# A change to a kernel

A Trainium2 kernel in raw Bass. Each change is traced through the code before it is run; then its result is given, and at the end why.

## The inputs

From the reference program:

~~~python
D_MODEL = 1024
BATCH = 1
SEQ = 512
DEPTH = 2
N_HEADS = 16
N_KV_HEADS = 2
HEAD_DIM = 64
GROUP = N_HEADS // N_KV_HEADS
ROT_DIM = HEAD_DIM // 4
ROPE_THETA = 500000.0
WINDOW = 128
BLOCK = 128
CONV_CH = D_MODEL // 2
CONV_WIDTH = 31
D_FF = -(-(8 * D_MODEL) // (3 * 256)) * 256
EPS = 1e-6
Q_W = N_HEADS * HEAD_DIM
KV_W = N_KV_HEADS * HEAD_DIM
IN_W = Q_W + 2 * KV_W + 2 * CONV_CH + 2 * D_MODEL
SPLITS = tuple(int(s) for s in np.cumsum([Q_W, KV_W, KV_W, CONV_CH, CONV_CH, D_MODEL])[:])
DEPTH_2 = 1
EXPAND = 2
D_MIX = EXPAND * D_MODEL
D_SSD = D_MIX // 2
D_SB = D_MIX - D_SSD
N_SSD_HEADS = D_SSD // HEAD_DIM
N_SB_HEADS = D_SB // HEAD_DIM
SSD_GROUPS = 2
SSD_STATE = 128
CONV_WIDTH_2 = 4
D_CONV = D_SSD + 2 * SSD_GROUPS * SSD_STATE
SSD_CHUNK = 128
SB_BLOCK = 128
D_FF_2 = -(-8 * D_MODEL // (3 * 256)) * 256
N_MOD = 6
IN_SPLITS = [int(s) for s in np.cumsum([D_SSD, D_CONV, N_SSD_HEADS, D_SB, D_SB])]
D_IN_PROJ = IN_SPLITS[-1] + D_SB
def setup_inputs(seed=0):
    out = dict(first_inputs(seed))
    for name, value in second_inputs(seed + 1).items():
        if name != "x":
            out[name + "_2"] = value
    return out
def setup_inputs(seed=0):
    import zlib
    import numpy as np
    out = dict(_drawn_inputs(seed))
    spreads = {}
    factors = {'norm_mix': 4.391,
     'q_norm': 8.0,
     'k_norm': 8.0,
     'sinks': 8.0,
     'conv_b': 2.93,
     'conv_ln_g': 5.027,
     'conv_ln_b': 5.571,
     'norm_ffn': 2.827,
     'b_ada_2': 5.878,
     'norm1_w_2': 8.0,
     'conv_b_2': 64.0,
     'd_skip_2': 200.0,
     'ssd_norm_w_2': 173.07,
     'q_norm_w_2': 80.627,
     'k_norm_w_2': 86.918,
     'norm2_w_2': 22.727}
    for name, (base, spread) in spreads.items():
        noise = np.random.default_rng([zlib.crc32(name.encode()), seed]).standard_normal(out[name].shape)
        drawn = base * np.exp(spread * noise) if base else spread * noise
        out[name] = __import__('jax').numpy.asarray(drawn.astype(out[name].dtype))
    for name, factor in factors.items():
        out[name] = (out[name] * factor).astype(out[name].dtype)
    return out
~~~

## The kernel

This version passes the check below. Parts that the changes do not touch are left out, as marked.

~~~python
import concourse.bass as bass
from concourse import mybir
from contextlib import ExitStack
F32, F32R, BF16, I32 = mybir.dt.float32, mybir.dt.float32r, mybir.dt.bfloat16, mybir.dt.int32
ACT, ALU = mybir.ActivationFunctionType, mybir.AluOpType
AX = mybir.AxisListType
P, T, D = 128, 512, 1024
KT = D // P
BLK = T // P
DEPTH = 2
HD, NH = 64, 16
FT = 22
# ... lines 13 to 15 left out
RW, RR = 4, 2
# ... lines 17 to 22 left out
    at, out = 0, {}
# ... lines 24 to 27 left out
LAYER_PARAMS, LAYER_COLS = columns([("norm_mix", KT), ("norm_ffn", KT), ("qk_gain", 9), ("sink", NH),
# ... lines 29 to 31 left out
                                ("conv_b", XT), ("dt_bias", 1), ("a_log", 1), ("d_skip", KT), ("ssd_norm", KT),
                                ("q_gain", 1), ("k_gain", 1)])
# ... lines 34 to 40 stand in the diff
            return on.enter_context(nc.sbuf_tensor(name, shape, dt))
        def stage(name):
            return ctx.enter_context(nc.semaphore(name))
        x = sb("x", [P, KT, T])
        with ExitStack() as region:
# ... lines 46 to 50 left out
        tmp = sb("tmp", [P, 6, T])
        par, cst = sb("par", [P, N_PARAMS]), sb("cst", [P, N_CONSTS])
# ... lines 53 to 59 stand in the diff
        small = sb("small", [P, 3])
        eps, q_gain, neg_a = small[:, 0:1], small[:, 1:2], small[:, 2:3]
        neg_sink = sb("neg_sink", [P, NH])
# ... lines 63 to 66 left out
        with ExitStack() as region:
# ... lines 68 to 86 left out
        with ExitStack() as region:
# ... lines 88 to 92 left out
            with ExitStack() as before_heads:
# ... lines 94 to 97 left out
                to_end, whole = sb("to_end", [P, BLK, NH], F32, before_heads), sb("whole", [P, BLK, NH], F32, before_heads)
            sb("under_v2", [P, BLK, D], F32, region)
            acs_t = sb("acs_t", [P, T], F32, region)
# ... lines 101 to 108 stand in the diff
            v2 = sb("v2", [P, BLK, D], F32, region)
            ls1 = sb("ls1", [P, 1280], F32, region)
        bank = ctx.enter_context(nc.psum_tensor("bank", [P, 8, T], F32))
# ... lines 112 to 126 left out
        sq_ready, sq_used = stage("sq_ready"), stage("sq_used")
        root_ready, rstd_ready = stage("root_ready"), stage("rstd_ready")
# ... lines 129 to 141 left out
        act_linked, dve_linked = stage("act_linked"), stage("dve_linked")
# ... lines 143 to 148 left out
        cb_ready, cb_out, bn_turned, bn_out = (stage(n) for n in ("cb_ready", "cb_out", "bn_turned", "bn_out"))
        xs_turned, xg_ready, xd_ready, state_ready, state_out = (stage(n) for n in ("xs_turned", "xg_ready", "xd_ready", "state_ready", "state_out"))
# ... lines 151 to 160 stand in the diff
        conv_summed, ln_summed = stage("conv_summed"), stage("ln_summed")
        rms_spread, scaled = stage("rms_spread"), stage("scaled")
# ... lines 163 to 166 left out
        ssd_added = stage("ssd_added")
        def par_l(l, name, j=0, n=1):
            at = l * LAYER_COLS + LAYER_PARAMS[name][0] + j
            return par[:, at:at + n]
        def par_m(name, j=0, n=1, rows=P):
            at = DEPTH * LAYER_COLS + MIX_PARAMS[name][0] + j
            return par[0:rows, at:at + n]
        def cst_of(name):
            at, n = CONSTS[name]
            return cst[:, at:at + n]
# ... lines 177 to 183 stand in the diff
        M_SWAP = [11, 14, 17, 19, 21, 23, 25, 27]
        EARLY_GATES = 3
        CO_FROM = 16 - EARLY_GATES
        ROOTS = 5
        KSUM, QSUM = 4, 16
        CB, MB, SB, RB = C_BLOCK2, DEPTH * M_LAYER, DEPTH * SQ_LAYER, ROOTS * DEPTH
        M_XBC, M_DT, M_Z, M_SQ, M_OUT = 0, 12, 13, 21, 37
        S_NORM1, S_SSD, S_HEADS, S_NORM2 = 0, 8, 16, 32
# ... lines 192 to 196 left out
        PAIRS = NH // 2
        def ssd_tile_after(t, i):
            n = SSD_FIRST * KT + SSD_STEP * t + i + 1
            return n // KT - 1 if n % KT == 0 else None
        v_tmp = [root, rstd]
# ... lines 202 to 207 stand in the diff
        @block.sync
        def _(sp):
            sp.dma_start(par[:, :], params).then_inc(params_in, 16)
            sp.dma_start(raw[:, 0, :], stream[0]).then_inc(raw_in[0], 16)
            first = CONSTS["keep"][0]
            sp.dma_start(cst[:, 0:first], consts[:, 0:first]).then_inc(consts_in, 16)
            sp.dma_start(raw[:, 1, :], stream[1]).then_inc(raw_in[1], 16)
            sp.dma_start(cst[:, first:], consts[:, first:]).then_inc(tables_in, 16)
            sp.dma_start(tmp[:, 4:6, :].rearrange("p a t -> p (a t)")[:, 0:5 * P], masks).then_inc(masks_in, 16)
            passes = (N_CHUNKS - RR) // RR
            with sp.Fori(0, passes) as i:
                for s in range(RR):
                    sp.wait_ge(lo_ready, i * RR + (s + 1))
                    sp.dma_start(raw[:, s, :], stream[bass.ds(i * RR + (s + RR), 1)].rearrange("a p n -> p (a n)")).then_inc(raw_in[s], 16)
            for c in range((passes + 1) * RR, N_CHUNKS):
                sp.wait_ge(lo_ready, c - RR + 1)
                sp.dma_start(raw[:, c % RR, :], stream[c]).then_inc(raw_in[c % RR], 16)
            for t in range(KT):
                sp.wait_ge(x_new, XN + 8 + t + 1)
                sp.dma_start(out_t[:, t, :], x[:, t, :]).then_inc(stored, 16)
            sp.wait_ge(stored, 16 * KT)
        @block.gpsimd
        def _(pool):
# ... lines 231 to 246 left out
            def tap(l, j):
# ... lines 248 to 255 left out
                if j == TAPS - 1:
                    pool.wait_ge(pool_linked, added)
                    nc.gpsimd.tensor_scalar(acc, acc, 0.5, par_l(l, "conv_b"), ALU.mult, ALU.add).then_inc(pool_conv, 1)
# ... lines 259 to 274 left out
        def _(act):
            links = [0]
            def link(instruction):
                links[0] += 1
                instruction.then_inc(act_linked, 1)
                act.wait_ge(act_linked, links[0])
# ... lines 281 to 291 left out
            def square(item, src):
                if item >= 2:
                    act.wait_ge(sq_used, item - 1)
                af(tmp[:, item % 2, :], src, ACT.Square).then_inc(sq_ready, 1)
            def root_of(item, dst, src, mean):
                act.wait_ge(sq_used, item)
                af(dst, src, ACT.Sqrt, bias=eps[0:src.shape[0], :], scale=mean).then_inc(root_ready, 1)
            def root_of_sum(n):
                act.wait_ge(sum_ready, n)
                if n <= N1:
                    af(root[:, :], bank[:, 4, :], ACT.Sqrt, bias=eps[:, :], scale=1.0 / D).then_inc(root_ready, 1)
                else:
                    af(rms[:, :], bank[:, 4, 0:BLK], ACT.Sqrt, bias=eps[:, :], scale=1.0 / D).then_inc(root_ready, 1)
            for j in range(4):
                act.dma_start(x[:, 2 * j:2 * j + 2, :], x_t[:, 2 * j:2 * j + 2, :]).then_inc(x_in[j], 16)
# ... lines 307 to 310 left out
            for l in range(DEPTH):
                c0, m0, s0 = l * C_LAYER, l * M_LAYER, l * SQ_LAYER
                for t in range(KT):
# ... lines 314 to 318 left out
                    af(hh[:, t, :], x[:, t, :], ACT.Copy, scale=par_l(l, "norm_mix", t)).then_inc(hh_ready, 1)
# ... lines 320 to 322 left out
                for t in range(CT):
                    round_chunk(c0 + C_U + 2 * t + RW)
                    act.wait_ge(lin_free, m0 + M_U + 2 * t + 1)
                    af(tmp[:, 2 + t % 2, :], tmp[:, 2 + t % 2, :], ACT.Tanh, scale=0.5).then_inc(half_tanh, 1)
# ... lines 327 to 339 left out
                act.wait_ge(sq_used, s0 + SQ_QK + 9)
                for n in range(BLK):
                    last = af(q_root[:, n * NH:n * NH + NH], bank[:, 4, QSUM + n * NH:QSUM + n * NH + NH], ACT.Sqrt, bias=q_floor[:, n:n + 1])
                last.then_inc(root_ready, 1)
                def gate(g):
# ... lines 345 to 347 left out
                    af(th[:, 1 - g // 8, g % 8, :], tmp[:, 2 + g % 2, :], ACT.Tanh, scale=0.5).then_inc(gate_tanh, 1)
# ... lines 349 to 351 left out
                def exps(g):
# ... lines 353 to 358 left out
                    for i in range(4):
                        kv, at = i // 2, n * NH + 2 * (2 * j + i % 2) + i // 2
                        af(prob[:, g % 2, i, lo:], bank[:, b + kv, (i % 2) * 2 * P + lo:(i % 2 + 1) * 2 * P], ACT.Exp,
                           bias=neg_max[:, g % 2, i:i + 1], scale=q_scale[:, at:at + 1], accum_out=den[:, g % 2, i:i + 1])
                    act.wait_ge(max_ready, 2 * (16 * l + g) + 2)
                    af(sink_exp[:, g % 2, :], sink_arg[:, g % 2, :], ACT.Exp).then_inc(exp_ready, 1)
                def merged_hi(m):
                    act.wait_ge(merged, KT * l + m + 1)
                    af(mh[:, m, :], tmp[:, 4 + m % 2, :], ACT.Copy, scale=0.5).then_inc(mh_ready, 1)
# ... lines 368 to 371 left out
                for g in range(16):
# ... lines 373 to 385 left out
                    if g == 9:
                        act.wait_ge(var_out, l + 1)
                        af(root[:, :], tmp[:, 5, :], ACT.Sqrt).then_inc(root_ready, 1)
                    if g == 11:
                        for t in range(CT):
                            act.wait_ge(conv_normed, CT * l + t + 1)
                            af(conv[:, t, :], conv[:, t, :], ACT.Silu, bias=par_l(l, "ln_b", t), scale=par_l(l, "ln_g", t)).then_inc(silu_ready, 1)
# ... lines 393 to 409 left out
                for t in range(KT):
# ... lines 411 to 414 left out
                    af(hh[:, t, :], x[:, t, :], ACT.Copy, scale=par_l(l, "norm_ffn", t)).then_inc(hh_ready, 1)
# ... lines 416 to 427 left out
                def load_ada(a):
                    if a >= 2:
                        act.wait_ge(ada_used, 24 * l + a - 1)
                    act.dma_start(ada_w[:, a % 2, :], ada[24 * l + a]).then_inc(ada_in[a % 2], 16)
# ... lines 432 to 438 left out
            def scaled_tiles(nu, shift):
                n = nu - N1
                def scale(t):
# ... lines 442 to 444 left out
                    af(tmp[:, 4 + t % 2, :], tmp[:, 2 + t % 2, :], ACT.Identity,
                       bias=mod[:, shift + t:shift + t + 1], scale=mod_gain[:, n, t:t + 1]).then_inc(scaled, 1)
# ... lines 447 to 460 left out
            for i in range(XT):
# ... lines 462 to 464 left out
                af(xc[:, i, :], xc[:, i, :], ACT.Silu, bias=par_m("conv_b", i)).then_inc(xc_ready, 1)
# ... lines 466 to 469 left out
            af(acs_t[:, :], acs_t[:, :], ACT.Ln, bias=1.0).then_inc(dt_log, 1)
# ... lines 471 to 484 left out
            def copy_v(t):
                act.wait_ge(used, CB + B_V + t + 1)
                if t >= 2:
                    act.wait_ge(v2_turned, t - 1)
                af(v_tmp[t % 2][:, :], bank[:, 6, :], ACT.Copy).then_inc(v2_copied, 1)
                round_chunk(CB + B_V + t + RW)
            def put_v(t):
                act.wait_ge(v2_turned, t + 1)
                af(v2[:, :, t * P:t * P + P], bank[:, 7, :].rearrange("p (a b) -> p a b", a=BLK), ACT.Copy).then_inc(v2_out, 1)
            for t in range(KT):
# ... lines 495 to 502 left out
                if t:
# ... lines 504 to 507 left out
                    square(SB + S_SSD + t - 1, z[:, t - 1, :])
            copy_v(KT - 1)
            act.wait_ge(y_out, KT)
            square(SB + S_SSD + KT - 1, z[:, KT - 1, :])
            put_v(KT - 1)
# ... lines 513 to 530 stand in the diff
            def heads_out(t):
                act.wait_ge(o_ready, t + 1)
                af(hh[:, t, :], bank[:, 7, :], ACT.Copy).then_inc(oh_ready, 1)
            for t in range(PAIRS):
                for e in range(2):
                    act.wait_ge(abs_ready, 2 * t + e + 1)
                    af(log1p[e], log1p[e], ACT.Exp, scale=-1.0).then_inc(log_exp, 1)
                for e in range(2):
                    act.wait_ge(log_exp, 2 * t + e + 1)
                    af(log1p[e], log1p[e], ACT.Ln, bias=1.0).then_inc(log1p_ready, 1)
# ... lines 541 to 573 left out
        def _(dve):
            links = [0]
            tt, ts, stt = nc.vector.tensor_tensor, nc.vector.tensor_scalar, nc.vector.scalar_tensor_tensor
            roots = [0]
            def link(instruction):
                links[0] += 1
                instruction.then_inc(dve_linked, 1)
                dve.wait_ge(dve_linked, links[0])
            def invert(dst, src):
                roots[0] += 1
                dve.wait_ge(root_ready, roots[0])
                nc.vector.reciprocal(dst, src).then_inc(rstd_ready, 1)
                dve.wait_ge(rstd_ready, roots[0])
            def add_square(item, t):
# ... lines 588 to 590 left out
                if t == 1:
                    tt(root[:, :], tmp[:, item % 2, :], tmp[:, 1 - item % 2, :], ALU.add).then_inc(sq_used, 2)
                else:
                    dve.wait_ge(sq_used, item + t)
                    tt(root[:, :], root[:, :], tmp[:, (item + t) % 2, :], ALU.add).then_inc(sq_used, 1)
            nc.vector.memset(eps[:, :], EPS).then_inc(eps_ready, 1)
            dve.wait_ge(params_in, 16)
            for l in range(DEPTH):
                c0, m0 = l * C_LAYER, l * M_LAYER
                def gained_rest(nu, t, gain):
                    dve.wait_ge(hh_ready, 8 * nu + t + 1)
                    stt(hl[:, t, :], x[:, t, :], gain, hh[:, t, :].bitcast(F32), ALU.mult, ALU.subtract).then_inc(hl_ready, 1)
# ... lines 603 to 606 left out
                def modulation():
                    dve.wait_ge(mod_sum, l + 1)
                    tt(mod[:, 24 * l:24 * l + 24], bank[:, 0, 0:24], par_m("b_ada", 24 * l, 24), ALU.add).then_inc(mod_ready, 1)
# ... lines 610 to 624 left out
                def taps(n):
                    for t, j in own[tapped[0]:tapped[0] + n]:
# ... lines 627 to 631 left out
                        if j == TAPS - 1:
                            ts(conv[:, t, :], acc, 0.5, par_l(l, "conv_b", t), ALU.mult, ALU.add).then_inc(conv_ready, 1)
                    tapped[0] += n
                for t in range(CT):
# ... lines 636 to 639 left out
                    tt(tmp[:, 2 + t % 2, :], bank[:, ma % 4, :], rstd[:, :], ALU.mult).then_inc(lin_free, 1)
# ... lines 641 to 646 left out
                    tt(tmp[:, 5, :], bank[:, (ma + 1) % 4, :], rstd[:, :], ALU.mult).then_inc(lin_free, 1)
                    dve.wait_ge(half_tanh, CT * l + t + 1)
                    dve.wait_ge(lin_free, m0 + ma + 2)
                    stt(glu[:, t, TAPS - 1:], tmp[:, 2 + t % 2, :], 1.0, tmp[:, 5, :], ALU.add, ALU.mult).then_inc(glu_ready, 1)
# ... lines 651 to 653 left out
                tt(k[:, :], bank[:, M_K % 4, :], rstd[:, :], ALU.mult).then_inc(lin_free, 1)
# ... lines 655 to 660 left out
                for t in range(KT):
# ... lines 662 to 664 left out
                    gain = par_l(l, "qk_gain", 1 + t)
                    stt(tmp[:, 4 + t % 2, :], bank[:, M_Q[t] % 4, :], gain, sin, ALU.mult, ALU.mult)
                    stt(q[:, t, :], bank[:, M_Q[t] % 4, :], gain, cos, ALU.mult, ALU.mult).then_inc(lin_free, 1)
                    if t:
                        turned_q(t - 1)
                    if t == 1:
                        invert(k_rstd[:, :], k_root[:, :])
                        nc.vector.tensor_copy(tmp[:, 2, :].rearrange("p (a b) -> p a b", b=HD), k_rstd[:, :].unsqueeze(2).to_broadcast([P, 2 * BLK, HD])).then_inc(k_wide, 1)
                        dve.wait_ge(k_spread, l + 1)
                        dve.wait_ge(lin_free, m0 + M_K + 1)
                        stt(k[:, :], k[:, :], par_l(l, "qk_gain", 0), bank[:, M_KSPREAD % 4, :], ALU.mult, ALU.mult).then_inc(lin_free, 1)
                    if t == 2:
# ... lines 677 to 679 left out
                        tt(k[:, :], k[:, :], tmp[:, 3, :], ALU.add).then_inc(k_ready, 1)
                    taps(TAPS_Q[t])
                dve.wait_ge(used, c0 + C_V + 1)
                tt(v_t[:, :], bank[:, M_V % 4, :], rstd[:, :], ALU.mult).then_inc(lin_free, 1)
                turned_q(KT - 1)
                taps(5)
                def gate(g, b):
# ... lines 687 to 689 left out
                    tt(tmp[:, 2 + g % 2, :], bank[:, b, :], rstd[:, :], ALU.mult).then_inc(gate_free, 1)
# ... lines 691 to 700 left out
                def maxima(g):
# ... lines 702 to 711 left out
                    tt(pairs_of(sink_arg[:, s, :]), of_heads(par_l(l, "sink", 0, NH)), pairs_of(neg_max[:, s, :]), ALU.add).then_inc(max_ready, 1)
# ... lines 713 to 806 left out
                for t in range(KT):
                    dve.wait_ge(used, c0 + C_WO + t + 1)
                    tt(x[:, t, :], x[:, t, :], bank[:, t % 4, :], ALU.add).then_inc(x_new, 1)
# ... lines 810 to 816 left out
                with dve.Fori(0, FT // 2) as i:
                    for p in range(2):
# ... lines 819 to 822 left out
                        tt(tmp[:, 2 + p, :], bank[:, b, :], rstd[:, :], ALU.mult).then_inc(lin_free, 1)
                        dve.wait_ge(used, i * 4 + (cg + 2 * p + 2))
                        tt(tmp[:, 4 + p, :], bank[:, b + 1, :] if b < 3 else bank[:, 0, :], rstd[:, :], ALU.mult).then_inc(lin_free, 1)
# ... lines 826 to 831 left out
                for a in range(24):
                    j, kk = a // KT, a % KT
                    dve.wait_ge(ada_in[a % 2], 16 * (12 * l + a // 2 + 1))
                    w, c_k, acc = ada_w[:, a % 2, :], cond[:, kk:kk + 1], ada_acc[:, j, :]
                    if kk:
                        stt(acc, w, c_k, acc, ALU.mult, ALU.add).then_inc(ada_used, 1)
# ... lines 838 to 840 left out
                for t in range(KT):
# ... lines 842 to 845 left out
                    tt(x[:, t, :], x[:, t, :], bank[:, t, :], ALU.add).then_inc(x_new, 1)
# ... lines 847 to 856 left out
            def scaled_tiles(nu, shift, half):
                n = nu - N1
                link(stt(mod_gain[:, n, :], mod[:, shift + 8:shift + 16], 1.0, par_m(half, 0, KT), ALU.add, ALU.mult))
                ts(q_gain[:, :], par_m("q_gain"), HD ** -0.5, None, ALU.mult).then_inc(mod_ready, 1)
# ... lines 861 to 888 left out
            ts(dt_t[:, :], bank[:, (MB + M_DT) % 4, :], par_m("dt_bias"), None, ALU.add).then_inc(lin_free, 1)
# ... lines 890 to 899 left out
            nc.vector.tensor_copy(dt_acs[:, :, :, :].rearrange("p a b c -> p (a b c)"), bank[:, 4, 0:2 * BLK * NH]).then_inc(dt_acs_ready, 1)
# ... lines 901 to 903 left out
            tt(to_end[:, :, :].rearrange("p a b -> p (a b)"), bank[:, 5, 0:BLK * NH], acs_n.rearrange("p a b -> p (a b)"), ALU.subtract).then_inc(end_diff, 1)
            for g in range(2):
                dve.wait_ge(cb_ready, g + 1)
                tt(cb[:, g, :].rearrange("p (a b) -> p a b", a=BLK), bank[:, 6, :].rearrange("p (a b) -> p a b", a=BLK) if g == 0 else bank[:, 7, :].rearrange("p (a b) -> p a b", a=BLK),
                                 keep.unsqueeze(1).to_broadcast([P, BLK, P]), ALU.mult).then_inc(cb_out, 1)
            for u in range(8):
                b, hf = u // 2, u % 2
                dve.wait_ge(xs_turned, u + 1)
                tt(xg[:, b, hf * T:hf * T + T].rearrange("p (a b) -> p a b", b=HD),
                                   bank[:, 4 + u % 4, :].rearrange("p (a b) -> p a b", b=HD),
                                   dt_n[:, b, 8 * hf:8 * hf + 8].unsqueeze(2).to_broadcast([P, 8, HD]), ALU.mult).then_inc(xg_ready, 1)
# ... lines 915 to 918 left out
            for b in range(3):
# ... lines 920 to 926 left out
                else:
                    dve.wait_ge(state_out, b)
                    link(tt(heads_of(carried[:, b, :]), heads_of(carried[:, b - 1, :]), per_head(whole[:, b, :]), ALU.mult))
                    tt(carried[:, b, :], carried[:, b, :], st, ALU.add).then_inc(state_out, 1)
            blocks_of = lambda ap: ap.rearrange("p (a b) -> p a b", a=BLK)
            def run_differences(t):
# ... lines 933 to 935 left out
                for e in range(2):
                    h, dst = 2 * t + e, within[t % 2][e]
                    link(tt(blocks_of(dst), blocks_of(bank[:, e, :]), acs_n[:, :, h].unsqueeze(2).to_broadcast([P, BLK, P]), ALU.subtract))
                    ts(dst, dst, 0.0, None, ALU.min).then_inc(run_diff, 1)
# ... lines 940 to 959 left out
            dve.wait_ge(v2_turned, KT)
            invert(rstd[:, :], root[:, :])
            invert(tmp[:, 2, :], root[:, :])
            for t in range(KT):
                stt(z[:, t, :], z[:, t, :], par_m("ssd_norm", t), rstd[:, :] if t < 4 else tmp[:, 2, :], ALU.mult, ALU.mult).then_inc(y_normed, 1)
            for t in range(KT):
                dve.wait_ge(ssdh_ready, t + 1)
# ... lines 967 to 991 stand in the diff
                ts(log1p[e].bitcast(I32), logit[e].bitcast(I32), 0x7FFFFFFF, None, ALU.bitwise_and).then_inc(abs_ready, 1)
            def softplus(t, e):
# ... lines 994 to 996 left out
                stt(soft[e], logit[e], 0.0, log1p[e], ALU.max, ALU.add).then_inc(soft_ready, 1)
                dve.wait_ge(soft_ready, 2 * t + e + 1)
                s1, s2, s3 = (soft[e][:, SB_AT[j]:SB_AT[j] + T - j * P] for j in (1, 2, 3))
                link(tt(later_soft[e][:, 2 * P:3 * P], s2[:, P:2 * P], s3, ALU.add))
                tt(later_soft[e][:, 0:P], s1[:, P:2 * P], s2[:, 0:P], ALU.add)
                tt(later_soft[e][:, P:2 * P], s1[:, 2 * P:3 * P], later_soft[e][:, 2 * P:3 * P], ALU.add).then_inc(suffix_ready, 1)
            def heads_out(t):
                dve.wait_ge(oh_ready, t + 1)
                tt(hl[:, t, :], bank[:, 7, :], hh[:, t, :].bitcast(F32), ALU.subtract).then_inc(ol_ready, 1)
# ... lines 1006 to 1012 stand in the diff
                add_ssd_after(t, 1)
# ... lines 1014 to 1020 left out
            for t in range(KT):
                dve.wait_ge(used, CB + B_WO + KT + t + 1)
                stt(x[:, t, :], bank[:, (MB + M_OUT + t) % 4, :], mod[:, 16 + t:17 + t], x[:, t, :], ALU.mult, ALU.add).then_inc(x_new, 1)
# ... lines 1024 to 1036 left out
            for t in range(KT):
# ... lines 1038 to 1041 left out
                stt(x[:, t, :], bank[:, t, :], mod[:, 40 + t:41 + t], x[:, t, :], ALU.mult, ALU.add).then_inc(x_new, 1)
        @block.tensor
        def _(pe):
            mm = nc.tensor.matmul
            def three(dst, slot, blk, xh, xl, start, stop):
                w = slice(blk * P, blk * P + P)
                mm(dst, wh[:, slot, w], xh, start=start, stop=False)
                mm(dst, wh[:, slot, w], xl, start=False, stop=False)
                return mm(dst, wl[:, slot, w], xh, start=False, stop=stop)
# ... lines 1051 to 1056 left out
            def sum_squares(item, dst, weights, start, stop):
                pe.wait_ge(sq_ready, item + 1)
                mm(dst, weights, tmp[:, item % 2, :], start=start, stop=stop).then_inc(sq_used, 1)
            def sum_of_squares(last_item):
                pe.wait_ge(sq_used, last_item + 1)
                mm(bank[:, 4, :], ones, root[:, :], start=True, stop=True).then_inc(sum_ready, 1)
            def sum_both_ways(last_item):
                pe.wait_ge(sq_used, last_item + 1)
                mm(bank[:, 4, :], ones, root[:, :], start=True, stop=True)
                for b in range(BLK):
                    last = mm(bank[:, 5, b:b + 1], root[:, b * P:b * P + P], ones[:, 0:1], start=True, stop=True)
                last.then_inc(sum_ready, 1)
            def spread_rms(n):
# ... lines 1070 to 1076 stand in the diff
            def modulation(l):
                pe.wait_ge(x_new, 16 * l + 9)
                pe.wait_ge(ada_used, 24 * (l + 1))
                for f in range(24):
                    last = mm(bank[:, 0, f:f + 1], ada_acc[:, f // KT, (f % KT) * P:(f % KT) * P + P], ones[:, 0:1], start=True, stop=True)
                last.then_inc(mod_sum, 1)
            pe.wait_ge(consts_in, 16)
            for l in range(DEPTH):
                c0, m0, s0 = l * C_LAYER, l * M_LAYER, l * SQ_LAYER
                def lin(c, m, before=lambda kk: None):
# ... lines 1087 to 1093 left out
                def with_inputs(kk):
                    pe.wait_ge(hl_ready, 16 * l + kk + 1)
                def head_sums(i):
                    pe.wait_ge(sq_ready, s0 + SQ_QK + i + 1)
                    if i < 2:
                        pe.wait_ge(root_ready, ROOTS * l + 1 + i)
# ... lines 1100 to 1102 left out
                    last.then_inc(sq_used, 1)
                def swap_q(t):
                    pe.wait_ge(lin_free, m0 + max(M_SWAP[t] - 3, M_Q[t] + 1))
                    mm(bank[:, M_SWAP[t] % 4, :], swap, tmp[:, 4 + t % 2, :], start=True, stop=True).then_inc(q_swapped, 1)
# ... lines 1107 to 1119 left out
                for t in range(1, KT):
# ... lines 1121 to 1129 left out
                    if t == 2:
                        pe.wait_ge(lin_free, m0 + M_KSPREAD + 1)
                        mm(bank[:, M_KSWAP % 4, :], swap, k[:, :], start=True, stop=True).then_inc(k_swapped, 1)
# ... lines 1133 to 1165 left out
                def out(m, b):
# ... lines 1167 to 1172 left out
                    for kk in range(CT):
                        if m == 0:
                            pe.wait_ge(cl_ready, CT * l + kk + 1)
# ... lines 1176 to 1180 left out
                pe.wait_ge(root_ready, ROOTS * l + 3)
                for g in range(16):
                    n, j = group(g)
                    if g == 7:
                        pe.wait_ge(conv_summed, l + 1)
                        pe.wait_ge(gate_free, 16 * l + g + EARLY_GATES)
                        mm(bank[:, 6, :], ones, tmp[:, 5, :], start=True, stop=True).then_inc(mean_ready, 1)
                    if g == 9:
                        pe.wait_ge(sq_used, s0 + SQ_LN + CT)
                        pe.wait_ge(gate_free, 16 * l + g + EARLY_GATES)
                        mm(bank[:, 6, :], ones, tmp[:, LN_TMP[0], :], start=True, stop=True).then_inc(ln_summed, 1)
# ... lines 1192 to 1225 left out
                def with_merged(kk):
                    pe.wait_ge(ml_ready, KT * l + kk + 1)
# ... lines 1228 to 1234 left out
                for s in range(4):
                    pe.wait_ge(x_new, 16 * l + 4 + (M_GU + s) % 4 + 1)
                    tile(cg + s, (cg + s) % RW, (M_GU + s) % 4, hh, hl,
                         (lambda kk: pe.wait_ge(hl_ready, 16 * l + 8 + kk + 1)) if s == 0 else lambda kk: None)
# ... lines 1239 to 1244 left out
                pe.wait_ge(root_ready, ROOTS * l + 5)
# ... lines 1246 to 1265 left out
            pe.wait_ge(sq_used, SB + S_NORM1 + KT)
# ... lines 1267 to 1271 left out
            for i in range(XT + 1):
                lin(CB + B_XBC + i, MB + i, (lambda kk: pe.wait_ge(hl_ready, 8 * N1 + kk + 1)) if i == 0 else lambda kk: None)
# ... lines 1274 to 1289 left out
            for t in range(KT):
                if t == 1:
                    pe.wait_ge(dt_ready, 1)
                    pe.wait_ge(root_ready, RB + 1)
# ... lines 1294 to 1339 left out
            def turn_v(t):
                pe.wait_ge(v2_copied, t + 1)
                if t:
                    pe.wait_ge(v2_out, t)
                for b in range(BLK):
                    last = turn(bank[:, 7, b * P:b * P + P], v_tmp[t % 2][:, b * P:b * P + P], ident)
                last.then_inc(v2_turned, 1)
# ... lines 1347 to 1361 left out
            for t in range(KT):
# ... lines 1363 to 1373 left out
                for b in range(BLK):
                    at = slice(b * P, b * P + P)
                    for e, half in enumerate(halves_of):
                        mm(bank[half, 2 + t % 2, at], xg[:, b, t * P + e * HD:t * P + e * HD + HD], within[t % 2][e][:, at],
                           start=b == 0, stop=b == 0, skip_group_check=True)
                pe.wait_ge(across_ready, 2 * t + 2)
                for b in range(1, BLK):
                    at = slice(b * P, b * P + P)
                    for e, half in enumerate(halves_of):
                        last = mm(bank[half, 2 + t % 2, at], carried[:, b - 1, t * P + e * HD:t * P + e * HD + HD], across[e][:, at],
                                  start=False, stop=True, skip_group_check=True)
                last.then_inc(y_ready, 1)
                if t:
# ... lines 1387 to 1404 stand in the diff
                    pe.wait_ge(run_exp, NH)
                    pe.wait_ge(lin_free, MB + M_SQ)
                else:
                    pe.wait_ge(lin_free, MB + M_SQ + i - 3)
                c = CB + B_Q + i
# ... lines 1410 to 1437 stand in the diff
                    pe.wait_ge(lin_free, MB + M_OUT)
                else:
                    pe.wait_ge(weight_ready, 2 * t)
                for j in (0, 1, 3, 2):
                    n = T - j * P
                    for e, half in enumerate(halves_of):
                        at = SB_BASE[e] + SB_AT[j]
                        mm(flat[:, at:at + n], k2[half, t, j * P:j * P + P], q2[half, t, j * P:T], start=j != 3, stop=False, skip_group_check=True)
                for e in range(2):
                    for j in (0, 1, 3, 2):
                        at = SB_BASE[e] + SB_AT[j]
                        last = mm(flat[:, at:at + P], ident_bf[:, :], diag_mask[:, :], start=False, stop=True, skip_group_check=True)
                    last.then_inc(logit_ready, 1)
# ... lines 1451 to 1458 stand in the diff
                    last = mm(flat[:, at:at + n], minus_later, src, start=False, stop=True, skip_group_check=True)
                    if j == 1:
                        pe.wait_ge(suffix_ready, h + 1)
                    if j < 3:
                        nxt = SB_AT[j + 1]
                        last = mm(flat[:, at + P:at + 2 * P], minus_ones, soft[e][:, nxt:nxt + P], start=False, stop=True, skip_group_check=True)
                    if j < 2:
                        last = mm(flat[:, at + 2 * P:at + n], minus_ones, later_soft[e][:, 0:2 * P] if j == 0 else later_soft[e][:, 2 * P:3 * P],
                                  start=False, stop=True, skip_group_check=True)
                last.then_inc(cum_ready, 1)
            def values(t):
                pe.wait_ge(weight_ready, 2 * t + 2)
# ... lines 1471 to 1477 stand in the diff
                        last = mm(bank[half, 7, j * P:T], v2[:, j, t * P + e * HD:t * P + e * HD + HD], soft[e][:, at:at + T - j * P],
                                  start=j == 0, stop=j == 3)
                last.then_inc(o_ready, 1)
            for t in range(PAIRS):
                n = SSD_FIRST * KT + SSD_STEP * t
                logits(t)
                ssd_block(n)
                ssd_block(n + 1)
# ... lines 1486 to 1494 left out
            for t in range(KT):
                if t < 4:
                    pe.wait_ge(weight_ready, NH)
# ... lines 1498 to 1500 left out
                tile(c, c % RW, (MB + M_OUT + t) % 4, hh, hl, (lambda kk: pe.wait_ge(ol_ready, kk + 1)) if t == 0 else lambda kk: None)
            pe.wait_ge(sq_used, SB + S_NORM2 + KT)
# ... lines 1503 to 1505 left out
            for s in range(4):
                pe.wait_ge(ffn_act, pg + s // 2 - 1)
                tile(cg + s, (cg + s) % RW, s, hh, hl, (lambda kk: pe.wait_ge(hl_ready, 8 * N2 + kk + 1)) if s == 0 else lambda kk: None)
            with pe.Fori(1, FT // 2) as i:
# ... lines 1510 to 1516 stand in the diff
            pe.wait_ge(al_ready, pg + FT)
            with pe.Fori(0, (FT - 2) // RW) as i:
# ... lines 1519 to 1521 left out
def arrange(inputs):
    import numpy as np
    f = {name: np.asarray(a) for name, a in inputs.items()}
    heads = np.arange(NH * HD).reshape(NH, HD)
# ... lines 1526 to 1530 left out
        return np.stack([a, b], axis=1).reshape(-1, P, D)
# ... lines 1532 to 1536 left out
        at = np.cumsum([0, NH * HD, P, P, CT * P, CT * P, D, D])
# ... lines 1538 to 1549 left out
    at = np.cumsum([0, D, XT * P, NH, D, D, D])
# ... lines 1551 to 1560 left out
    stream = np.concatenate(chunks)
    par = np.concatenate(cols, axis=1)
    i = np.arange(P)
    cst = np.zeros((P, N_CONSTS), np.float32)
# ... lines 1565 to 1582 left out
    cs, sn = np.ones((P, T), np.float32), np.zeros((P, T), np.float32)
    for h in range(2):
        cs[64 * h:64 * h + 8], cs[64 * h + 8:64 * h + 16] = np.cos(ang), np.cos(ang)
        sn[64 * h:64 * h + 8], sn[64 * h + 8:64 * h + 16] = -np.sin(ang), np.sin(ang)
    put("cos", cs)
    put("sin", sn)
    s = np.arange(2 * P)[None, :]
    rel = i[:, None] + P - s
    win = np.where((rel >= 0) & (rel < P), 0.0, NEG).astype(np.float32)
# ... lines 1592 to 1600 stand in the diff
    from concourse.bass_utils import run_bass_kernel_spmd
    nc = bacc.Bacc("TRN2", target_bir_lowering=False, num_devices=1)
    arrays, args = {}, []
    for name, a in arrange(inputs).items():
        a = np.ascontiguousarray(a)
        arrays[name] = a
        args.append(nc.dram_tensor(name, a.shape, mybir.dt.from_np(a.dtype), kind="ExternalInput").ap())
    args.append(nc.dram_tensor("out_t", (P, KT, T), F32, kind="ExternalOutput").ap())
    build(nc, *args)
# ... lines 1610 to 1612 left out
~~~

## The check

Each version is built for the chip and then run in the instruction-level simulator with its race detector on. The run must end, and the outputs must be finite and agree with the reference within bounds. A version can fail by a data race, a semaphore race, a deadlock, NaN or inf, wrong values, a read of memory that it has not written, or a refusal by the build. The simulator fills memory that was never written with NaN and refuses most reads of bytes that still belong to an earlier tile.

## Change 1, to the kernel above

~~~diff
--- before.py
+++ after.py
@@ -34,7 +34,7 @@
 N_PARAMS = LAYER_COLS * DEPTH + MIX_COLS
 CONSTS, N_CONSTS = columns([("ident", P), ("ones", P), ("halves", 64), ("later", P), ("keep", P), ("swap", P),
                             ("cos", T), ("sin", T)])
-def build(nc, x_t, stream, ada, params, consts, masks, spreads, out_t):
+def build(nc, x_t, stream, ada, params, consts, masks, out_t):
     ctx = ExitStack()
     with ctx:
         def sb(name, shape, dt=F32, on=ctx):
@@ -53,7 +53,6 @@
         win_mask, diag_mask = sb("win_mask", [P, 2 * 2 * P], BF16), sb("diag_mask", [P, P], BF16)
         ident_bf = sb("ident_bf", [P, P], BF16)
         rstd, root = sb("rstd", [P, T]), sb("root", [P, T])
-        rstd_q, rstd_k = root[0:NH, :], rstd[0:NH, :]
         cond = sb("cond", [P, KT])
         mod = sb("mod", [P, 48])
         mod_gain = sb("mod_gain", [P, 2, KT])
@@ -101,8 +100,6 @@
             dt_acs = sb("dt_acs", [P, 2, BLK, NH], F32, region)
         with ExitStack() as region:
             sh_ = sb("ssd_h", [P, KT, T], F32R, region)
-            with ExitStack() as early:
-                spread2 = sb("spread2", [NH, 8, P], F32, early)
             sp1 = sb("sp1", [P, 2048], F32, region)
             sl_ = sb("ssd_l", [P, KT, T], F32R, region)
             q2, k2 = sb("q2", [P, KT, T], F32, region), sb("k2", [P, KT, T], F32, region)
@@ -151,10 +148,9 @@
         run_ready, run_diff, run_exp, diff_exp = (stage(n) for n in ("run_ready", "run_diff", "run_exp", "diff_exp"))
         within_ready, across_ready, y_ready, y_out = (stage(n) for n in ("within_ready", "across_ready", "y_ready", "y_out"))
         y_normed, ssdh_ready, ssdl_ready = (stage(n) for n in ("y_normed", "ssdh_ready", "ssdl_ready"))
-        spread2_in, rb2_ready, qk2_normed, v2_turned, v2_out = (stage(n) for n in ("spread2_in", "rb2_ready", "qk2_normed", "v2_turned", "v2_out"))
+        blocks_ready, head_root, head_rstd, qk2_normed, v2_turned, v2_out = (stage(n) for n in ("blocks_ready", "head_root", "head_rstd", "qk2_normed", "v2_turned", "v2_out"))
         logit_ready, abs_ready, log_exp, log1p_ready, soft_ready, cum_ready, weight_ready, o_ready, oh_ready, ol_ready = (
             stage(n) for n in ("logit_ready", "abs_ready", "log_exp", "log1p_ready", "soft_ready", "cum_ready", "weight_ready", "o_ready", "oh_ready", "ol_ready"))
-        minus_ready = stage("minus_ready")
         pool_linked, pool_conv = stage("pool_linked"), stage("pool_conv")
         mean_out, var_out, gated = stage("mean_out"), stage("var_out"), stage("gated")
         co_ready, co_out = stage("co_ready"), stage("co_out")
@@ -177,7 +173,7 @@
         ident, ones, swap, halves = cst_of("ident"), cst_of("ones"), cst_of("swap"), cst_of("halves")
         cos, sin = cst_of("cos"), cst_of("sin")
         minus_later, keep = cst_of("later"), cst_of("keep")
-        minus_ones = swap
+        minus_ones, head_blocks = keep, swap
         SQ_MIX, SQ_QK, SQ_LN, SQ_FFN, SQ_LAYER = 0, 8, 17, 21, 29
         M_U, M_K, M_KSPREAD, M_KSWAP, M_V, M_VT, M_GU, M_LAYER = 0, 8, 12, 15, 26, 28, 29, 73
         M_Q = [9, 10, 13, 16, 18, 20, 22, 24]
@@ -202,6 +198,9 @@
         within = [[tmp[:, 2, :], tmp[:, 3, :]], [cos, sin]]
         across = [tmp[:, 4, :], tmp[:, 5, :]]
         SQUARES_AFTER = {0: [], 1: [], 2: [], 3: [0], 4: [1, 2], 5: [3, 4]}
+        ROOTS_AT = {0: [], 1: [], 9: [7, 8]} | {i: [i - 2] for i in range(2, 9)}
+        NORMS_AT = {0: [], 1: [], 2: [], 3: [0], 4: [1, 2], 9: [7, 8]} | {i: [i - 2] for i in range(5, 9)}
+        SSD_BANK = {1: 7}
         def group(g):
             return g % 4, g // 4
         block = ctx.enter_context(nc.Block())
@@ -513,18 +512,22 @@
             root_of(SB + S_SSD + 4, root[:, :], bank[:, 4, :], 1.0 / (D // 2))
             act.wait_ge(rstd_ready, RB + 2)
             root_of(SB + S_SSD + 8, root[:, :], bank[:, 5, :], 1.0 / (D // 2))
-            act.dma_start(spread2[:, :, :], spreads[0:NH, 0:8, :]).then_inc(spread2_in, 16)
             for t in range(KT):
                 act.wait_ge(y_normed, t + 1)
                 af(sh_[:, t, :], z[:, t, :], ACT.Copy).then_inc(ssdh_ready, 1)
+            def head_root_of(j):
+                act.wait_ge(sq_used, SB + S_HEADS + j + 1)
+                if j >= 2:
+                    act.wait_ge(qk2_normed, j - 1)
+                af(tmp[:, 2 + j % 2, :], bank[:, 4 + j % 2, :], ACT.Sqrt, bias=eps[:, :], scale=1.0 / HD).then_inc(head_root, 1)
             for i in range(16):
                 act.wait_ge(used, CB + B_Q + i + 1)
                 round_chunk(CB + B_Q + i + RW)
                 act.wait_ge(lin_free, MB + M_SQ + i + 1)
                 square(SB + S_HEADS + i, q2[:, i, :] if i < 8 else k2[:, i - 8, :])
-                if i == 8:
-                    root_of(SB + S_HEADS + 8, rstd_q, bank[0:NH, 6, :], 1.0 / HD)
-            root_of(SB + S_HEADS + 16, rstd_k, bank[0:NH, 7, :], 1.0 / HD)
+                for j in ROOTS_AT.get(i, [i - 1]):
+                    head_root_of(j)
+            head_root_of(15)
             for t in range(SSD_FIRST):
                 act.wait_ge(used, CB + B_WO + t + 1)
                 round_chunk(CB + B_WO + t + RW)
@@ -967,25 +970,26 @@
                 tt(sl_[:, t, :], z[:, t, :], sh_[:, t, :].bitcast(F32), ALU.subtract).then_inc(ssdl_ready, 1)
             def norm_head(i):
                 dst, gain = (q2[:, i, :], q_gain[:, :]) if i < 8 else (k2[:, i - 8, :], par_m("k_gain"))
-                dve.wait_ge(rb2_ready, i + 1)
-                stt(dst, dst, gain, bank[:, 4 + i % 2, :], ALU.mult, ALU.mult).then_inc(qk2_normed, 1)
+                dve.wait_ge(head_root, i + 1)
+                nc.vector.reciprocal(tmp[:, 2 + i % 2, :], tmp[:, 2 + i % 2, :]).then_inc(head_rstd, 1)
+                dve.wait_ge(head_rstd, i + 1)
+                stt(dst, dst, gain, tmp[:, 2 + i % 2, :], ALU.mult, ALU.mult).then_inc(qk2_normed, 1)
+            nc.vector.memset(minus_ones, -1.0)
+            nc.vector.memset(head_blocks, 0.0)
+            link(nc.vector.memset(head_blocks[0:HD, 0:HD], 1.0))
+            nc.vector.memset(head_blocks[HD:P, HD:P], 1.0).then_inc(blocks_ready, 1)
             dve.wait_ge(lin_free, MB + M_SQ)
             dve.wait_ge(ssdl_ready, KT)
             for i in range(16):
                 dve.wait_ge(used, CB + B_Q + i + 1)
                 nc.vector.tensor_copy(q2[:, i, :] if i < 8 else k2[:, i - 8, :], bank[:, (MB + M_SQ + i) % 4, :]).then_inc(lin_free, 1)
-                if i == 8:
-                    invert(rstd_q, rstd_q)
-                if i in (11, 12, 13, 14):
-                    norm_head(2 * (i - 11))
-                    norm_head(2 * (i - 11) + 1)
+                for j in NORMS_AT.get(i, [i - 1]):
+                    norm_head(j)
             def add_ssd(t):
                 dve.wait_ge(used, CB + B_WO + t + 1)
-                stt(x[:, t, :], bank[:, 6, :], mod[:, 16 + t:17 + t], x[:, t, :], ALU.mult, ALU.add).then_inc(ssd_added, 1)
-            invert(rstd_k, rstd_k)
+                stt(x[:, t, :], bank[:, SSD_BANK.get(t, 6), :], mod[:, 16 + t:17 + t], x[:, t, :], ALU.mult, ALU.add).then_inc(ssd_added, 1)
             add_ssd(0)
-            for i in range(8, 16):
-                norm_head(i)
+            norm_head(15)
             add_ssd(1)
             def absolute(t, e):
                 dve.wait_ge(logit_ready, 2 * t + e + 1)
@@ -1006,7 +1010,6 @@
             def add_ssd_after(t, i):
                 if ssd_tile_after(t, i) is not None:
                     add_ssd(ssd_tile_after(t, i))
-            nc.vector.memset(minus_ones, -1.0).then_inc(minus_ready, 1)
             for t in range(PAIRS):
                 absolute(t, 0)
                 absolute(t, 1)
@@ -1070,7 +1073,7 @@
                 for b in range(BLK):
                     last = mm(bank[:, 4, b:b + 1], root[:, b * P:b * P + P], ones[:, 0:1], start=True, stop=True)
                 last.then_inc(sum_ready, 1)
-                pe.wait_ge(rstd_ready, RB + 1 if n == 0 else RB + 6)
+                pe.wait_ge(rstd_ready, RB + 1 if n == 0 else RB + 4)
                 for b in range(BLK):
                     last = mm(bank[:, 5, b * P:b * P + P], rms[:, b:b + 1].to_broadcast([P, P]), ident, start=True, stop=True)
                 last.then_inc(rms_spread, 1)
@@ -1387,18 +1390,12 @@
                     sum_y(t - 1)
             sum_y(KT - 1)
             turn_v(KT - 1)
-            def spread_heads(i):
-                if i in (0, 8):
-                    pe.wait_ge(rstd_ready, RB + 4 + i // 8)
-                    pe.wait_ge(spread2_in, 16)
+            def head_squares(i):
+                if i == 0:
+                    pe.wait_ge(blocks_ready, 1)
                 if i >= 2:
-                    pe.wait_ge(qk2_normed, i - 1)
-                mm(bank[:, 4 + i % 2, :], spread2[:, i % 8, :], rstd_q if i < 8 else rstd_k, start=True, stop=True).then_inc(rb2_ready, 1)
-            def head_squares(i):
-                j = i % 8
-                if i == 8:
-                    pe.wait_ge(v2_out, KT)
-                sum_squares(SB + S_HEADS + i, bank[0:NH, 6 + i // 8, :], halves[:, 30 - 2 * j:46 - 2 * j], j == 0, j == 7)
+                    pe.wait_ge(head_root, i - 1)
+                sum_squares(SB + S_HEADS + i, bank[:, 4 + i % 2, :], head_blocks, True, True)
             for i in range(16):
                 if i < 4:
                     pe.wait_ge(y_out, KT)
@@ -1410,28 +1407,25 @@
                 tile(c, c % RW, (MB + M_SQ + i) % 4, hh, hl)
                 for j in SQUARES_AFTER.get(i, [i - 1]):
                     head_squares(j)
-                if i in (11, 12, 13, 14):
-                    spread_heads(2 * (i - 11))
-                    spread_heads(2 * (i - 11) + 1)
-            head_squares(15)
             def ssd_block(n):
                 t, kk = n // KT, n % KT
                 c = CB + B_WO + t
                 if kk == 0:
                     pe.wait_ge(lo_ready, c + 1)
-                    if t:
+                    if t >= 2:
                         pe.wait_ge(ssd_added, t)
                     else:
                         pe.wait_ge(ssdl_ready, KT)
-                        pe.wait_ge(qk2_normed, 8)
-                last = three(bank[:, 6, :], c % RW, kk, sh_[:, kk, :], sl_[:, kk, :], kk == 0, kk == KT - 1)
+                    if t == 1:
+                        pe.wait_ge(v2_out, KT)
+                last = three(bank[:, SSD_BANK.get(t, 6), :], c % RW, kk, sh_[:, kk, :], sl_[:, kk, :], kk == 0, kk == KT - 1)
                 if kk == KT - 1:
                     last.then_inc(used, 1)
-            for n in range(KT):
+            for n in range(2):
                 ssd_block(n)
-            for n in range(KT):
-                spread_heads(8 + n)
-                ssd_block(KT + n)
+            head_squares(15)
+            for n in range(2, 2 * KT):
+                ssd_block(n)
             def logits(t):
                 if t == 0:
                     pe.wait_ge(qk2_normed, 16)
@@ -1451,8 +1445,6 @@
             def later_sums(h):
                 e = h % 2
                 pe.wait_ge(soft_ready, h + 1)
-                if h == 0:
-                    pe.wait_ge(minus_ready, 1)
                 for j in (2, 3, 1, 0):
                     at, n = SB_BASE[e] + SB_AT[j], T - j * P
                     src = soft[e][:, SB_AT[j]:SB_AT[j] + n]
@@ -1471,7 +1463,7 @@
                 if t:
                     pe.wait_ge(ol_ready, t)
                 else:
-                    pe.wait_ge(v2_out, KT)
+                    pe.wait_ge(ssd_added, 2)
                 for j in range(BLK):
                     for e, half in enumerate(halves_of):
                         at = SB_AT[j]
@@ -1510,7 +1502,7 @@
                 for s in range(4):
                     pe.wait_ge(ffn_act, i * 2 + (pg + s // 2 - 1))
                     tile(i * 4 + (cg + s), (cg + s) % RW, s, hh, hl)
-            pe.wait_ge(root_ready, RB + 6)
+            pe.wait_ge(root_ready, RB + 4)
             pe.wait_ge(al_ready, pg + 1)
             cd = CB + B_DN
             down(cd, cd % RW, bass.ts(0, T), True, False, (ffn_act, pg + FT))
@@ -1592,9 +1584,7 @@
     masks = np.concatenate([win, win, np.where(i[:, None] >= i[None, :], NEG, 0.0)], axis=1).astype(np.float32)
     x_t = f["x"][0].T.reshape(KT, P, T).transpose(1, 0, 2)
     ada = f["w_ada_2"][0].reshape(KT, P, 6, D).transpose(2, 0, 1, 3).reshape(48, P, D)
-    row, tile_, at = np.arange(32)[:, None, None], np.arange(16)[None, :, None], i[None, None, :]
-    spreads = (row == 2 * tile_ + (at >= HD)).astype(np.float32)
-    return {"x_t": x_t, "stream": stream, "ada": ada, "params": par, "consts": cst, "masks": masks, "spreads": spreads}
+    return {"x_t": x_t, "stream": stream, "ada": ada, "params": par, "consts": cst, "masks": masks}
 def kernel(**inputs):
     import numpy as np
     import concourse.bacc as bacc
~~~

### Trace

1. Hunks, in order.
 - `spreads`, `spread2`, `rstd_q`/`rstd_k`, `spread2_in`, `rb2_ready` and `minus_ready` go. `blocks_ready`, `head_root` and `head_rstd` arrive.
 - `minus_ones` moves from `swap` to `keep`; `head_blocks` takes `swap`.
 - New tables: `ROOTS_AT`, `NORMS_AT`, `SSD_BANK = {1: 7}`.
 - ScalarE: `head_root_of(j)` takes bank 4+j%2 into `tmp[:, 2 + j % 2, :]`.
 - VectorE: four memsets, reciprocal in place, then the multiply; `add_ssd` picks bank 6 or 7.
 - Root counts `RB + 6` become `RB + 4`.
 - TensorE: `head_squares` writes one full bank per tile; `ssd_block` waits change; `head_squares(15)` comes after two blocks; `values` waits for `ssd_added` 2.
 - `arrange` drops one array.

2. Arguments: the returned dict gives x_t, stream, ada, params, consts, masks, then out_t, which matches the new signature. `spread2` was freed before `sp1` was allocated, so removing it takes no space from anyone.

3. Root counts. Before: one norm root, two SSD roots, two head roots, then norm 2 as the sixth. Both head `root_of` calls and both head `invert` calls leave, so norm 2 is the fourth. `head_root_of` increments `head_root`, not `root_ready`. Both printed waits say `RB + 4`. Closed.

4. Values: is the sum right? `head_blocks` is 1 in [0:64, 0:64] and [64:128, 64:128], zero elsewhere. Each output row holds the sum over its own head's 64 rows, already spread. Sqrt with scale 1/64 and eps, then the reciprocal, gives the former factor. The last square is item SB+16+15, so norm 2 still begins at 32.

5. Can the three engines block one another in the 16 tiles? TensorE runs square sums 0 after tile 3, 1 and 2 after tile 4, 3 and 4 after tile 5, then i-1.
 - Sum 0 needs only square 0 and `blocks_ready`. ScalarE's square 2 needs sum 0, then root 0 runs.
 - Sum 2 needs `head_root` 1: root 0 at ScalarE's i=2. Tile 4's chunk was rounded at i=0.
 - ScalarE i=4: square 4 needs sum 2; root 2 needs sum 2 and `qk2_normed` 1. VectorE makes norm 0 at i=3 after root 0. Sum 4 then needs `head_root` 3, which is root 2.
 - VectorE i=4: copy 4 precedes norms 1 and 2, so ScalarE's `lin_free` wait for copy 4 passes first.
 - VectorE i=6: copy 6, then norm 4; root 4 is at ScalarE i=6 and needs sum 4, issued after tile 5, and norm 2. It moves.

6. The catch-up at i=9: square 9 needs sum 7, after tile 8. Root 7 needs norm 5. Root 8 needs sum 8 (after tile 9, with `head_root` 7 from root 6 at i=8) and norm 6 from VectorE's i=8. VectorE i=9 copies first, then norms 7 and 8. At i=10 root 9 needs sum 9 after tile 10 and norm 7. No cycle.

7. The tail: root 14 at i=15 needs sum 14 after tile 15. TensorE then runs blocks 0 and 1, whose chunk B_WO was rounded at i=12, and sum 15 needs square 15 and `head_root` 14 (root 13, at i=14). VectorE's `add_ssd(0)` waits for block 7, after sum 15; `norm_head(15)` follows, then `add_ssd(1)`. `logits(0)` waits for 16 norms. All are reachable.

8. Banks 4 and 5: does sum 0 or 1 overwrite an SSD sum still being read? ScalarE reads both in `root_of` ahead of the square that raises `sq_ready`, and its queue is strict FIFO by the Trainium skill (PSUM page). Sum i≥2 waits for `head_root` i-1, the root that emptied the same bank. Logits come after `qk2_normed` 16, which implies root 15. Closed.

9. Bank 6: the removed `qk2_normed` 8 protected head sums that no longer live there. V tiles in bank 6 were copied before `turn_v(KT - 1)`, which TensorE passed with `v2_copied` 8. Bank 7: block 8 waits `v2_out` KT; tile 1 is read by `add_ssd(1)`, and `values(0)` waits `ssd_added` 2. Its dropped `v2_out` wait is covered by block 8 on the same engine. Tile 2 back in bank 6 waits `ssd_added` 2.

10. `tmp[:, 2:4]`: VectorE reads `tmp[:, 2, :]` for `z` at t ≥ 4; ScalarE has waited `y_normed` 8. TensorE's `within` reads ended before `y_out` KT, also waited. Root j≥2 waits `qk2_normed` j-1, the last reader of that slot. Reciprocal to multiply is read-after-write on VectorE, which the skill's VectorE page calls unsafe unfenced; `dve.wait_ge(head_rstd, i + 1)` fences it.

11. `keep` and `swap`: the printed reader of `keep` is the `cb` multiply on VectorE, earlier in its queue, with completed `link`s between. `swap`'s TensorE readers belong to the two layers, whose results VectorE awaited. `minus_ones` is first read after `soft_ready`, a much later VectorE increment. An unincremented write made visible by a later increment is also how `stt(tmp[:, 4 + t % 2, :]...)` reaches `swap_q`; here a completed `link` lies between as well.

12. The memsets: `memset(head_blocks, 0.0)` and the first quarter's 1.0 overlap with no wait; the link sits after the second. Is this a write-write race? The VectorE page warns of stale reads after a write; it also states that a next op does not start until the pipe empties, and the PSUM page states strict FIFO. Neither memset reads, and both outputs start in quadrant 0. The third memset starts at partition 64, legal, and follows the link. On that engine order the ones land last. Whether the detector demands a semaphore for this pair is the open point. The printed lines give no decisive counterpart.

13. Weighing: counts, banks and schedules all close. The riskiest new access is the overlapping memset pair, closed only by VectorE's in-order queue; next is tile 1 in bank 7, closed by `pe.wait_ge(v2_out, KT)` and `pe.wait_ge(ssd_added, 2)`. The forecast is a pass, with a data race at the memsets as the alternative.

Verdict before the run: it passes the check (chance of passing: 72 in 100).

### Result

The version failed with a data race.

~~~text
RaceCondition: Single-core race (core 0)
WRITE(cst) without proper synchronization with prior op WRITE(cst) which is DVE instruction #1195, but this WRITE is only synchronized with DVE instructions through #1185.
Prior Instruction I-5222 : DVE Memset out=[dt.float32@cst_set+576:[[1728, 128], [1, 128]]] mode=Const constant=0 
Current Instruction I-5223 : DVE Memset out=[dt.float32@cst_set+576:[[1728, 64], [1, 64]]] mode=Const constant=1065353216  update:S[dve_linked]++1
~~~

## Trying a fix

Steps 12 and 13 already found this fault. Prior #1195 is `memset(head_blocks, 0.0)`; the later WRITE sets its first quarter to 1.0 and is synchronized only through #1185. Offset 576 is `swap`, hence `head_blocks`. The detector wants a completion wait between the two memsets.

~~~diff
--- before.py
+++ after.py
@@ -976,5 +976,5 @@
                 stt(dst, dst, gain, tmp[:, 2 + i % 2, :], ALU.mult, ALU.mult).then_inc(qk2_normed, 1)
             nc.vector.memset(minus_ones, -1.0)
-            nc.vector.memset(head_blocks, 0.0)
+            link(nc.vector.memset(head_blocks, 0.0))
             link(nc.vector.memset(head_blocks[0:HD, 0:HD], 1.0))
             nc.vector.memset(head_blocks[HD:P, HD:P], 1.0).then_inc(blocks_ready, 1)
~~~

The added `link` waits for the zero fill before either quarter is written; the existing `link` keeps the first quarter complete before `blocks_ready`. The `dve_linked` total and the `links` list advance together, so later links still match. The quarters are disjoint. Everything after the memsets was not reached by the first run: the root and norm schedule, bank 7 and the later reads of `minus_ones` carry the remaining risk, though their printed waits close. Chance of passing: 86 in 100.

The patched version passed the check.

The pass confirms that the check needed a completion wait between the zero fill and the first quarter, and that the `head_root` schedule, bank 7 and both `RB + 4` waits hold in the simulator; the patched version was not run on a chip. It cures the fault and keeps the whole change. It gives up the possible overlap of those two memsets. Whether the older `link` on the first quarter is still needed was not tested.

## Why change 1 failed

The message states the rule that decides the case: a write over bytes that an earlier VectorE instruction wrote must be synchronized with that instruction, and queue order on the same engine does not satisfy the checker. `link` waits only after the instruction it wraps, so the link that change 1 has here comes after the second write has been issued.

Before the change no such pair stood here: `swap` took one memset, `nc.vector.memset(minus_ones, -1.0).then_inc(minus_ready, 1)`, and nothing overwrote part of it.

Harm on a chip is unclear. The Trainium skill's VectorE page measures stale same-engine reads after writes, not two overlapping writes. It says that the next op waits for the pipe to empty, then adds that one which is not held starts earlier. Both memsets start in quadrant 0, so by its model the second is not held on that account.

The trace in hindsight. Step 12 reached the exact pair, asked the right question and leaned the wrong way. It said "On that engine order the ones land last", taking strict FIFO and the drain as completion order for two writes. It left out the page's further statement that an op which is not held starts earlier. It then called the demand for a semaphore open, and step 13 treated the pair as closed "only by VectorE's in-order queue".

The printed code pointed to the other answer. This kernel pays for a completion wait between dependent instructions of one engine: `link` exists for it, and `norm_head` uses `head_rstd` the same way. The one link that change 1 has here stands between the second and third memsets of `head_blocks`, whose 64 by 64 quarters are disjoint, while the first overlapping pair has no wait between its members. The patched version puts one there.

Step 11's remark that a completed `link` lies after the memsets concerns later readers in `swap` and `keep`. It orders nothing between the zero memset and the first quarter.

To carry over. When a change clears a buffer and then overwrites part of it on the same VectorE queue, check for a completion wait between each overlapping pair of writes. Queue order does not satisfy this checker, and a link after the second write comes too late.
